# A change to a kernel

A Trainium2 kernel in Tile. Each change is traced through the code before it is run; then its result is given, and at the end why.

## The inputs

From the reference program:

~~~python
D_MODEL = 1024
BATCH = 1
SEQ = 1024
DEPTH = 1
CHUNK = 64
EPS = 1e-6
D_MIX = D_MODEL
CONV_K = 4
SSD_HEADS = 8
SSD_HEAD_DIM = 64
SSD_DIM = SSD_HEADS * SSD_HEAD_DIM
SSD_GROUPS = 2
SSD_STATE = 128
SSD_CONV_DIM = SSD_DIM + 2 * SSD_GROUPS * SSD_STATE
ATT_HEADS = 4
ATT_KV_HEADS = 2
ATT_HEAD_DIM = 64
ATT_DIM = ATT_HEADS * ATT_HEAD_DIM
ATT_KV_DIM = ATT_KV_HEADS * ATT_HEAD_DIM
WINDOW = 128
WIN_CHUNKS = WINDOW // CHUNK
GDN_HEADS = 4
GDN_HEAD_K = 64
GDN_HEAD_V = 64
GDN_KDIM = GDN_HEADS * GDN_HEAD_K
GDN_DIM = GDN_HEADS * GDN_HEAD_V
GDN_CONV_DIM = 2 * GDN_KDIM + GDN_DIM
FF = ((8 * D_MODEL // 3 + 255) // 256) * 256
IN_SIZES = (ATT_DIM, ATT_KV_DIM, ATT_KV_DIM,
            SSD_DIM, SSD_CONV_DIM, SSD_HEADS,
            GDN_CONV_DIM, GDN_DIM, GDN_HEADS, GDN_HEADS)
IN_COLS = sum(IN_SIZES)
kernel_name = "hybrid_ssd_swa_gdn_sandwich_block"
_drawn_inputs = setup_inputs
def setup_inputs(seed: int = 0) -> dict:
    key = jax.random.key(seed)
    ks = jax.random.split(key, 24)
    L = DEPTH
    def nrm(k, shape, scale):
        return jax.random.normal(k, shape, jnp.float32) * scale
    def gain(k, shape):
        return 1.0 + 0.05 * jax.random.normal(k, shape, jnp.float32)
    def dt_bias_init(k, shape):
        u = jax.random.uniform(k, shape, jnp.float32, math.log(1e-3), math.log(1e-1))
        dtv = jnp.exp(u)
        return dtv + jnp.log(-jnp.expm1(-dtv))
    def a_log_init(k, shape):
        return jnp.log(jax.random.uniform(k, shape, jnp.float32, 1.0, 16.0))
    return {
        "x": nrm(ks[0], (BATCH, SEQ, D_MODEL), 1.0),
        "pre_mix_norm": gain(ks[1], (L, D_MODEL)),
        "post_mix_norm": gain(ks[2], (L, D_MODEL)),
        "pre_ffn_norm": gain(ks[3], (L, D_MODEL)),
        "post_ffn_norm": gain(ks[4], (L, D_MODEL)),
        "w_in": nrm(ks[5], (L, D_MODEL, IN_COLS), D_MODEL ** -0.5),
        "w_out": nrm(ks[6], (L, D_MIX, D_MODEL), D_MIX ** -0.5),
        "attn_sinks": nrm(ks[7], (L, ATT_HEADS), 0.5),
        "ssd_conv_w": nrm(ks[8], (L, CONV_K, SSD_CONV_DIM), CONV_K ** -0.5),
        "ssd_conv_b": nrm(ks[9], (L, SSD_CONV_DIM), 0.01),
        "ssd_dt_bias": dt_bias_init(ks[10], (L, SSD_HEADS)),
        "ssd_A_log": a_log_init(ks[11], (L, SSD_HEADS)),
        "ssd_D": 1.0 + 0.1 * jax.random.normal(ks[12], (L, SSD_HEADS), jnp.float32),
        "ssd_norm_w": gain(ks[13], (L, SSD_DIM)),
        "gdn_conv_w": nrm(ks[14], (L, CONV_K, GDN_CONV_DIM), CONV_K ** -0.5),
        "gdn_dt_bias": dt_bias_init(ks[15], (L, GDN_HEADS)),
        "gdn_A_log": a_log_init(ks[16], (L, GDN_HEADS)),
        "gdn_norm_w": gain(ks[17], (L, GDN_HEAD_V)),
        "ffn_w_gate": nrm(ks[18], (L, D_MODEL, FF), D_MODEL ** -0.5),
        "ffn_w_up": nrm(ks[19], (L, D_MODEL, FF), D_MODEL ** -0.5),
        "ffn_w_down": nrm(ks[20], (L, FF, D_MODEL), FF ** -0.5),
    }
def setup_inputs(seed=0):
    import zlib
    import numpy as np
    out = dict(_drawn_inputs(seed))
    spreads = {}
    factors = {'attn_sinks': 64.0,
     'ssd_conv_b': 5.464,
     'gdn_dt_bias': 34.68,
     'gdn_norm_w': 3.663,
     'gdn_A_log': 8.0}
    for name, (base, spread) in spreads.items():
        noise = np.random.default_rng([zlib.crc32(name.encode()), seed]).standard_normal(out[name].shape)
        drawn = base * np.exp(spread * noise) if base else spread * noise
        out[name] = __import__('jax').numpy.asarray(drawn.astype(out[name].dtype))
    for name, factor in factors.items():
        out[name] = (out[name] * factor).astype(out[name].dtype)
    return out
~~~

## The kernel

This version passes the check below. Parts that the changes do not touch are left out, as marked.

~~~python
import math
from contextlib import ExitStack
import numpy as np
import concourse.bass as bass
import concourse.tile as tile
from concourse import mybir
F32 = mybir.dt.float32
F32R = mybir.dt.float32r
AF = mybir.ActivationFunctionType
ALU = mybir.AluOpType
PSUM = bass.MemoryType.PSUM
DRAM = bass.MemoryType.DRAM
AX = mybir.AxisListType.X
P = 128
SEQ = 1024
D = 1024
KB = D // P
HT = 512
NT = HT // P
FF = 2816
NF = FF // P
EPS = 1e-6
NEG = -1e30
GT = 4
ACTS = 17
KQS = 2
SB = 2
WC = 544
# ... lines 29 to 40 stand in the diff
O_AQ, O_AK, O_AV, O_Z, O_X, O_DT, O_G, O_GZ, O_GB, O_GA = (
    0, 256, 384, 512, 1024, 2048, 2056, 2824, 3080, 3084)
INS = ["x", "pre_mix_norm", "post_mix_norm", "pre_ffn_norm", "post_ffn_norm", "w_in", "w_out",
       "attn_sinks", "ssd_conv_w", "ssd_conv_b", "ssd_dt_bias", "ssd_A_log", "ssd_D", "ssd_norm_w",
       "gdn_conv_w", "gdn_dt_bias", "gdn_A_log", "gdn_norm_w", "ffn_w_gate", "ffn_w_up",
# ... lines 46 to 62 left out
def trunk(ctx, tc, a):
    nc = tc.nc
    dma = nc.sync.dma_start
    act = nc.scalar.activation
    vec, pool, pe = nc.vector, nc.gpsimd, nc.tensor
    stt = vec.scalar_tensor_tensor
# ... lines 69 to 81 stand in the diff
    ps_at = ph1.enter_context(tc.tile_pool(name="ps_at", bufs=2, space=PSUM))
# ... lines 83 to 88 stand in the diff
    with tc.high_priority():
        dma(cst[:, 0:128], a["consts"][:, 0:128])
    ident, upper, ones, neg_dist = cst[:, 0:128], cst[:, 128:256], cst[:, 256:384], cst[:, 384:640]
    mhalf = perm.tile([P, 8], F32, name="mhalf")
    pool.memset(mhalf, -0.5)
# ... lines 94 to 106 left out
    def load_rest():
        dma(cst[:, 128:], a["consts"][:, 128:640])
        tmp = cpool.tile([P, HT + 3], F32, tag="cb", name="ctmp")
        dma(tmp[:, 0:140], a["consts"][:, 640:780])
        act(out=ident_r, in_=ident, func=AF.Copy)
        act(out=mask_r, in_=tmp[:, 0:128], func=AF.Copy)
        act(out=sel_r, in_=tmp[0:24, 128:140], func=AF.Copy)
# ... lines 114 to 131 left out
        for nm, b0, c0 in (("gdn", 8, 0), ("gdn", 11, 384), ("ssd", 0, 0), ("ssd", 4, 512)):
            n = 3 if nm == "gdn" else 4
            cw = cpool.tile([P, HT + 3], F32, tag="cb", name=f"cw_{nm}{c0}")
            if nm == "gdn":
                pool.memset(cw[0:5, 0:n * P], 0.0)
            dma(cw[0:4, 0:n * P], a[f"{nm}_conv_w"][0][:, c0:c0 + n * P])
            if nm == "ssd":
                dma(cw[4:5, 0:n * P], a["ssd_conv_b"][:, c0:c0 + n * P])
# ... lines 140 to 142 left out
        act(out=wconv.rearrange("p b k -> p (b k)"), in_=pt[:, 0:70], func=AF.Copy, scale=0.5)
    def bc(ap, n):
        return ap[:, :, None].to_broadcast([ap.shape[0], ap.shape[1], n])
    def rsq(v, n, stream="mm"):
        r = small.tile([P, 8], F32, tag=f"rsq_{stream}", name="rsq")
        pool.tensor_tensor(r[:, 0:n], v, mhalf[:, 0:n], op=ALU.pow)
        return r[:, 0:n]
    def split_eng():
        cnt[0] += 1
        return pool if phase[0] == 1 and cnt[0] % 2 else vec
    def split_piece(name, n, width, hi, lo, fill):
        def v(t):
            return t[:, 0:n * width].rearrange("p (k c) -> p k c", k=n)
        with tc.high_priority():
            raw = wpool.tile([P, WC], F32, tag="wr", name=f"wr_{name}")
            for dst, src in fill:
                dma(v(raw)[:, :, dst:dst + src.shape[1]], src.rearrange("(k p) c -> p k c", p=P))
            act(out=v(hi), in_=v(raw), func=AF.Copy)
# ... lines 161 to 168 stand in the diff
        for k0 in range(0, kb, n0):
            n = min(n0, kb - k0)
            nm = f"{name}{k0}"
            out += split_piece(nm, n, width, *(tiles or wpair)(nm),
                               [(dst, src[k0 * P:(k0 + n) * P]) for dst, src in srcs])
        return out
    def gemm_rows(ps, hl, wp, tsl):
        for k, ((hi, lo), (whi, wlo)) in enumerate(zip(hl, wp)):
            pe.matmul(ps, hi[:, tsl], whi, start=k == 0, stop=False)
            pe.matmul(ps, hi[:, tsl], wlo, start=False, stop=False)
            pe.matmul(ps, lo[:, tsl], whi, start=False, stop=k == len(wp) - 1)
    def gemm(ps, wp, hl):
        for k, ((whi, wlo), (hi, lo)) in enumerate(zip(wp, hl)):
            pe.matmul(ps, whi, hi, start=k == 0, stop=False)
            pe.matmul(ps, whi, lo, start=False, stop=False)
            pe.matmul(ps, wlo, hi, start=False, stop=k == len(wp) - 1)
    def split_alloc(name, hp):
        return [(hp.tile([P, HT], F32R, tag="hhi", name=f"hhi_{name}{k}", bufs=KB),
                 hp.tile([P, HT], F32R, tag="hlo", name=f"hlo_{name}{k}", bufs=KB))
                for k in range(KB)]
    def split_T(name, nats, t0, out, wcols, streams=("mm",)):
        n = len(nats)
        s = slice(t0 * P, (t0 + n) * P)
        for i, k0 in enumerate(range(0, KB, NT // n)):
# ... lines 193 to 197 left out
            for e in range(NT // n):
# ... lines 199 to 201 left out
                act(out=out[k][0][:, s], in_=q, func=AF.Copy, scale=w)
                stt(out=out[k][1][:, s], in0=q, scalar=w, in1=f32(out[k][0][:, s]),
                    op0=ALU.mult, op1=ALU.subtract)
    def cols_of(xt):
        return lambda k: xt[:, k * P:(k + 1) * P]
    def halves_of(o):
        return lambda k: o[k // 4][:, k % 4 * P:(k % 4 + 1) * P]
    def pair_of(xt):
        return [xt[:, 0:HT], xt[:, HT:D]]
    def rms_scale(t_nat):
        ss = small.tile([P, 2], F32, tag="ss", name="ss")
        for g in range(2):
            junk = jpool[0].tile([P, 512], mybir.dt.bfloat16, tag=jpool[1], name="junk", bufs=1)
            act(out=junk, in_=t_nat[:, g * 512:(g + 1) * 512], func=AF.Square,
                accum_out=ss[:, g:g + 1])
        return mean_rsq(ss, "mm")
    def mean_rsq(ss, name):
        v = small.tile([P, 1], F32, tag="ssv", name="ssv")
        vec.tensor_reduce(v, ss, axis=AX, op=ALU.add)
        vec.tensor_scalar(v, v, 1.0 / D, EPS, op0=ALU.mult, op1=ALU.add)
        return rsq(v, 1)
    w_in = a["w_in"][0]
    x_in = a["x"][0]
# ... lines 225 to 231 stand in the diff
    stp = ph1.enter_context(tc.tile_pool(name="stp", bufs=1))
    cpool = ph1.enter_context(tc.tile_pool(name="cpool", bufs=2))
    jpool[:] = [cpool, "junk"]
    carry = stp.tile([P, 14, 3], F32, name="carry")
    S_bd = stp.tile([P, 2, P], F32, name="S_bd")
# ... lines 237 to 239 left out
    def load_norm(h):
        def load(t):
            xt = npool.tile([P, D], F32, tag="nat", name=f"x_{h}{t}")
            r0 = h * HT + t * P
            dma(xt, x_in[r0:r0 + P])
            return xt
        xts = []
        with tc.high_priority():
            for t in range(NT):
                if h == 0 and t == 2:
                    break
                xts.append(load(t))
                if h == 0 and t == 0:
                    dma(nw8[:, 0:P], a["pre_mix_norm"][0].rearrange("(k p) -> k p", p=P))
        for t in range(len(xts), NT):
            xts.append(load(t))
        hT = split_alloc(f"a{h}", hpool)
# ... lines 257 to 259 left out
        for step in STEPS if h == 0 else (NT,):
            nats = []
            for xt in xts[t0:t0 + step]:
                r = rms_scale(xt)
                for g in range(2):
                    s = slice(g * HT, (g + 1) * HT)
                    vec.tensor_scalar(xt[:, s], xt[:, s], r, None, op0=ALU.mult)
                nats.append(cols_of(xt))
            split_T(f"a{h}", nats, t0, hT, 0, ("gd", "sd", "at", "mm") if h == 0 else ("mm",))
            t0 += step
        return hT
    def proj(h, hT, name, parts):
        wp = piece(f"{name}{h}", parts, KB)
        ps = ps_mm.tile([P, HT], F32, tag="mm", name=f"mm_{name}{h}")
        gemm(ps, wp, hT)
        return ps
    def proj_rows(h, hT, name, parts, width, evac):
        wp = piece(f"{name}{h}", parts, KB, width)
        for t in range(NT):
            ps = ps_mm.tile([P, HT], F32, tag="mm", name=f"mm_{name}{h}{t}")
            gemm_rows(ps[:, 0:width], hT, wp, slice(t * P, (t + 1) * P))
            evac(t, ps)
    def conv_block(h, hT, name, col, b, out):
        ps = proj(h, hT, name, [(0, w_in[:, col:col + P])])
# ... lines 284 to 288 left out
        act(out=cb[:, 3:], in_=ps, func=AF.Copy)
# ... lines 290 to 292 left out
        act(out=u, in_=ps, func=AF.Identity, scale=wconv[:, b, 3:4], bias=wconv[:, b, 4:5])
        for i in (2, 1, 0):
            stt(out=u, in0=cb[:, i:i + HT], scalar=wconv[:, b, i:i + 1], in1=u,
# ... lines 296 to 298 left out
        stt(out=out, in0=th, scalar=1.0, in1=u, op0=ALU.add, op1=ALU.mult)
    def gate_rows(h, hT, name, parts, width, more=None):
        out = [ablk(f"{name}{h}{i}") for i in range(2)]
        tiles = [out[t // 2][:, t % 2 * 256:(t % 2 + 1) * 256] for t in range(NT)]
        def evac(t, ps):
            th = cpool.tile([P, HT + 3], F32, tag="cb", name=f"gth_{name}{h}{t}")[:, 0:256]
            act(out=th, in_=ps[:, 0:256], func=AF.Tanh, scale=0.5)
            stt(out=tiles[t], in0=th, scalar=1.0, in1=ps[:, 0:256], op0=ALU.add, op1=ALU.mult)
            if more is not None:
                more(t, ps)
        proj_rows(h, hT, name, parts, width, evac)
        return tiles
    def ablk(name):
        return apool.tile([P, HT], F32, tag="act", name=name)
    def decay_block(h, hT):
        dtn = hsm.tile([P, NT, 16], F32, tag="dtn", name=f"dtn{h}", bufs=1)
        gz = gate_rows(h, hT, "gz", [(0, w_in[:, O_GZ:O_GZ + 264]), (264, w_in[:, O_DT:O_DT + 8])], 272,
                       lambda t, ps: act(out=dtn[:, t, :], in_=ps[:, 256:272], func=AF.Copy))
        def sm(name, c=12, dt=F32):
            return hsm.tile([P, NT, c], dt, tag=name, name=f"{name}{h}")
        def tmp(name):
            return hsm.tile([P, NT, 12], F32, tag=name, name=f"{name}{h}", bufs=1)
        y = tmp("y")
        vec.tensor_tensor(y, dtn[:, :, 4:16], row12[:, 0:1, :].to_broadcast([P, NT, 12]), op=ALU.add)
        beta = sm("beta", 4)
        act(out=beta, in_=dtn[:, :, 0:4], func=AF.Tanh, scale=0.5)
        vec.tensor_scalar(beta, beta, 1.0, 0.5, op0=ALU.add, op1=ALU.mult)
        ay = tmp("ay")
        stt(out=ay, in0=y, scalar=-1.0, in1=y, op0=ALU.mult, op1=ALU.max)
        e = tmp("e")
        act(out=e, in_=ay, func=AF.Exp, scale=-1.0)
        d = tmp("d")
        vec.tensor_scalar(d, e, 2.0, None, op0=ALU.add)
        vec.reciprocal(d, d)
        s = tmp("s")
        vec.tensor_tensor(s, e, d, op=ALU.mult)
        z = tmp("z")
        vec.tensor_tensor(z, s, s, op=ALU.mult)
        q = tmp("q")
        vec.tensor_scalar(q, z, 1.0 / 19.0, None, op0=ALU.mult)
        for n in (17, 15, 13, 11, 9, 7, 5, 3):
            stt(out=q, in0=q, scalar=1.0 / n, in1=z, op0=ALU.add, op1=ALU.mult)
        stt(out=q, in0=q, scalar=1.0, in1=s, op0=ALU.add, op1=ALU.mult)
        vec.tensor_scalar(y, y, 0.0, None, op0=ALU.max)
        sp = sm("sp")
        stt(out=sp, in0=q, scalar=2.0, in1=y, op0=ALU.mult, op1=ALU.add)
        da = tmp("da")
        stt(out=da, in0=sp, scalar=-1.0, in1=arow[:, None, :].to_broadcast([P, NT, 12]),
# ... lines 347 to 359 left out
        vec.tensor_tensor(dec, tot3, cs, op=ALU.subtract)
# ... lines 361 to 366 left out
        p2 = mx(f"tp_cs{h}", "gd")
# ... lines 368 to 402 left out
        vec.tensor_reduce(ssq, sq, axis=AX, op=ALU.add)
        vec.tensor_scalar(ssq, ssq, EPS, None, op0=ALU.add)
# ... lines 405 to 448 left out
    def gdn_inv(gs, vd, i):
# ... lines 450 to 461 left out
        T2 = mp([P, 8, 32], "T2")
# ... lines 463 to 468 left out
        p1 = mx(f"lx{n}", "gd")
        x1 = p1[:, 0:256].rearrange("p (h c) -> p h c", h=8)
        X = mp([P, 8, 32], "X32")
        for A in (0, 64):
            B = A + 32
# ... lines 474 to 476 left out
        p2 = mx(f"lv{n}", "gd")
# ... lines 478 to 482 left out
        for A in (64, 0):
            B = A + 32
# ... lines 485 to 487 left out
        p3 = mx(f"lX{n}", "gd")
# ... lines 489 to 492 left out
        p4 = mx(f"lV{n}", "gd")
        v3 = p4.rearrange("p (h c) -> p h c", h=8)
# ... lines 495 to 499 left out
    def gdn_scan(g, vT):
        n, t, tsl, sc, kq = g["n"], g["t"], g["tsl"], g["sc"], g["kq"]
        first = g["h"] == 0 and t == 0
# ... lines 503 to 554 left out
        vec.tensor_reduce(s4, sq, axis=AX, op=ALU.add)
        rq2 = small.tile([P, 4], F32, tag="grq2", name=f"grq2{n}")
        pool.tensor_tensor(rq2, g["rq"], g["rq"], op=ALU.mult)
        vec.tensor_tensor(s4, s4, rq2, op=ALU.mult)
# ... lines 559 to 562 left out
        vec.tensor_tensor(oo, oo, bc(cm, 64), op=ALU.mult)
        pool.tensor_tensor(oo, oo, gz, op=ALU.mult)
        dma(mixd[g["h"] * NT + t][:, 768:1024], oo.rearrange("p h d -> p (h d)"))
    def ssd_tile(h, t, g, sc, xT, BT, CT, z):
        n = f"{h}{t}{g}"
        first, last = h == 0 and t == 0, h == 1 and t == NT - 1
        tsl = slice(t * P, (t + 1) * P)
        hs, as_ = slice(4 * g, 4 * g + 4), slice(4 * g + 4, 4 * g + 8)
        def s256(tag, bufs=SB):
# ... lines 572 to 608 left out
        vec.tensor_tensor(y, yd, xd, op=ALU.add)
        vec.tensor_tensor(y, y, v4(z), op=ALU.mult)
        ss = small.tile([P, 1], F32, tag="sss", name=f"sss{n}")
# ... lines 612 to 614 left out
        vec.tensor_scalar(y, y, r, None, op0=ALU.mult)
        dma(mixd[h * NT + t][:, 256 + g * 256:512 + g * 256], y.rearrange("p h d -> p (h d)"))
    def att_tile(h, t, kv, aq, ak, av, prev):
        n = f"{h}{t}{kv}"
        first = h == 0 and t == 0
# ... lines 620 to 623 left out
        def s2(tag):
            return small.tile([P, 2], F32, tag=tag, name=f"{tag}{n}", bufs=2)
# ... lines 626 to 640 left out
        m, nm, es, sm = s2("am"), s2("anm"), s2("aes"), s2("asm")
        vec.tensor_reduce(m, sc_[:, :, k0:], axis=AX, op=ALU.max)
        stt(out=m, in0=m, scalar=0.125, in1=sinks[:, hs], op0=ALU.mult, op1=ALU.max)
# ... lines 644 to 649 left out
        vec.tensor_tensor(sm, sm, es, op=ALU.add)
        vec.reciprocal(sm, sm)
        pT = mpool.tile([P, 2, 2, P], F32, tag="apT", name=f"apT{n}")
        kts = [1] if first else [0, 1]
# ... lines 654 to 657 left out
        act(out=pT[:, kts[0]:], in_=pp[:, kts[0]:], func=AF.Copy)
# ... lines 659 to 671 left out
        dma(mixd[h * NT + t][:, kv * P:(kv + 1) * P], o.rearrange("p h d -> p (h d)"))
    att_prev = [None]
    cols = lambda c: w_in[:, c:c + P]
    def half(h, hT, order):
# ... lines 676 to 684 left out
        def values():
            vT = st["v"] = []
            for b in range(2):
                vT.append(ablk(f"gv{h}{b}"))
# ... lines 689 to 693 left out
        def ssd_blocks(g):
            blk = st[g] = {}
            for nm, b in (("B", 4 + g), ("C", 6 + g), ("x0", 2 * g), ("x1", 2 * g + 1)):
                blk[nm] = ablk(f"{nm}{h}{g}")
                conv_block(h, hT, f"{nm}{g}", O_X + b * P, b, blk[nm])
            blk["z"] = gate_rows(h, hT, f"z{g}",
                                 [(0, w_in[:, O_Z + g * 256:O_Z + (g + 1) * 256])], 256)
        def ssd(g, t):
            blk = st[g]
            ssd_tile(h, t, g, st["sc"], (blk["x0"], blk["x1"]), blk["B"], blk["C"], blk["z"][t])
        def att_blocks():
            aq = []
            for b in range(2):
                ps = proj(h, hT, f"aq{b}", [(0, w_in[:, b * 64:b * 64 + 64]),
                                            (64, w_in[:, 128 + b * 64:192 + b * 64])])
                aq.append(ablk(f"aq{h}{b}"))
                act(out=aq[b], in_=ps, func=AF.Copy)
            ps = proj(h, hT, "ak", [(0, cols(O_AK))])
            ak = ablk(f"ak{h}")
            act(out=ak, in_=ps, func=AF.Copy)
            ps = proj(h, hT, "av", [(0, cols(O_AV))])
            avT = cpool.tile([P, HT + 3], F32, tag="cb", name=f"avT{h}")[:, 0:HT]
            act(out=avT, in_=ps, func=AF.Copy)
# ... lines 717 to 720 left out
            act(out=av, in_=ps.rearrange("p (t c) -> p t c", t=NT), func=AF.Copy)
# ... lines 722 to 729 left out
        steps = dict(K=keys, V=values, G=scan, S=ssd_blocks, s=ssd, A=att_blocks, a=att, N=after)
        for step in order.split():
            steps[step[0]](*[int(c) for c in step[1:]])
        return st.get("next")
    def block(name, h, mT, hT, gw, ntile, wtiles, otile, rows, pair, streams):
        step = 2 if pair else NT
        for t0 in range(0, NT, step):
            nats = []
            for t in range(t0, t0 + step):
                mt = ntile(f"mixn{h}{t}")
                for e in range(2):
                    dma(mt[e], mixd[h * NT + t][:, e * HT:(e + 1) * HT])
                nats.append(halves_of(mt))
            split_T(f"m{h}", nats, t0, mT, 16, streams[:1])
        rows = rows()
        ng = D // gw
        o = [[] for _ in range(NT)]
        ss = [small.tile([P, ng], F32, tag=f"oss{ng}", name=f"oss{h}{t}", bufs=NT) for t in range(NT)]
        for g in range(ng):
            c0 = g * gw
            wp = piece(f"wo{h}{g}", [(0, a["w_out"][0][:, c0:c0 + gw])], KB, gw, wtiles)
            for t in range(NT):
                r0 = h * NT + t
                if g == ng - 1:
                    xt = npool.tile([P, D], F32, tag="nat", name=f"res{h}{t}")
                    dma(xt, x_in[r0 * P:(r0 + 1) * P])
                ps = ps_mm.tile([P, HT], F32, tag="mm", name=f"mm_o{h}{g}{t}")[:, 0:gw]
                gemm_rows(ps, mT, wp, slice(t * P, (t + 1) * P))
                if c0 % HT == 0:
                    o[t].append(otile(f"o{h}{g}{t}", t, c0 // HT))
                q = slice(c0 % HT, c0 % HT + gw)
                vec.tensor_tensor(o[t][-1][:, q], ps, rows[c0 // HT][:, q], op=ALU.mult)
                junk = jpool[0].tile([P, 512], mybir.dt.bfloat16, tag=jpool[1], name="junko", bufs=1)
                act(out=junk[:, 0:gw], in_=ps, func=AF.Square, accum_out=ss[t][:, g:g + 1])
                if g < ng - 1:
                    continue
                r = mean_rsq(ss[t], name)
# ... lines 767 to 773 stand in the diff
                    if e < SC:
                        act(out=o[t][e], in_=src, func=AF.Copy, scale=r)
                    else:
                        vec.tensor_scalar(o[t][e], src, r, None, op0=ALU.mult)
                if t % 2:
                    split_T(f"f{h}", [halves_of(o[t - 1]), halves_of(o[t])], t - 1, hT, 8, streams[1:])
        return hT
    def norm_rows(src, tiles):
        for g in range(2):
            dma(tiles[g], src[:, g * HT:(g + 1) * HT].to_broadcast([P, HT]))
        return tiles
    hT = load_norm(0)
    load_rest()
    hT = half(0, hT, ORD[0])
    half(1, hT, ORD[1])
    mT = split_alloc("m0", hpool)
    mT_h0 = block("o0", 0, mT, mT, 256, lambda nm: pair_of(npool.tile([P, D], F32, tag="nat", name=nm)), wpair, lambda nm, t, g: ablk(nm),
# ... lines 791 to 829 stand in the diff
        turn[0] += 1
        whi, wlo = wt
        for k, (hi, lo) in enumerate(hb[blk]):
            s = slice(k * P, (k + 1) * P)
            pe.matmul(ps, whi[:, s], hi, start=k == 0, stop=False)
            pe.matmul(ps, whi[:, s], lo, start=False, stop=False)
            pe.matmul(ps, wlo[:, s], hi, start=False, stop=k == KH - 1)
        return ps
    def keep(nm, ps):
# ... lines 839 to 992 stand in the diff
        nprod[0] += 1
# ... lines 994 to 1002 stand in the diff
            (ah, al), (bh, bl) = parts[i]
            s = slice(j * P, (j + 1) * P)
            pe.matmul(ps[j], ah[:, s], bh, start=i == 0, stop=False)
            pe.matmul(ps[j], ah[:, s], bl, start=False, stop=False)
# ... lines 1007 to 1048 stand in the diff
            act(out=dst[j], in_=ps, func=AF.Copy)
# ... lines 1050 to 1072 stand in the diff
        r = mean_rsq(sums[t], f"f{t}")
# ... lines 1074 to 1094 stand in the diff
    nc = bacc.Bacc("TRN2", target_bir_lowering=False, num_devices=1)
    arrays, args = {}, {}
    def add(name, arr):
        arr = np.ascontiguousarray(arr)
        arrays[f"in_{name}_dram"] = arr
        args[name] = nc.dram_tensor(f"in_{name}_dram", arr.shape, mybir.dt.from_np(arr.dtype),
# ... lines 1101 to 1109 left out
    args["out"] = nc.dram_tensor("out_0_dram", (1, SEQ, D), F32, kind="ExternalOutput").ap()
    with tile.TileContext(nc, schedule_with_timeline_sim=True) as tc:
        with ExitStack() as ctx:
            trunk(ctx, tc, args)
    r = run_bass_kernel_spmd(nc, [arrays], core_ids=[0])
    return r.results[0]["out_0_dram"]
~~~

## The check

Each version is built for the chip and then run in the instruction-level simulator with its race detector on. The run must end, and the outputs must be finite and agree with the reference within bounds. A version can fail by a data race, a semaphore race, a deadlock, NaN or inf, wrong values, a read of memory that it has not written, or a refusal by the build. The simulator fills memory that was never written with NaN and refuses most reads of bytes that still belong to an earlier tile. Tile gives a tile its slot at its first write; tiles of one tag take their slots in the order in which the code first writes them, while other ready work may be reordered; a deadlock over slots is found when the kernel is built.

## Change 1, to the kernel above

~~~diff
--- before.py
+++ after.py
@@ -29,12 +29,11 @@
 ORD = ("K V G0 G1 G2 G3 S0 s00 s01 s02 s03 S1 s10 s11 s12 s13 A N a0 a1 a2 a3",
        "K V G0 G1 G2 G3 S0 s00 s01 s02 s03 S1 s10 s11 s12 s13 A a0 a1 a2 a3")
 STEPS = (1, 1, 2)
-EARLY = 2
-WS = 8
+EARLY = 3
+WS = 6
 BIG = 40
 TMP = 14
 RAW = 4
-WS1 = 6
 SC = 1
 CG = P // (GT * 16)
 CW = 32 // CG
@@ -69,13 +68,13 @@
     def f32(ap):
         return ap.bitcast(F32)
     perm = ctx.enter_context(tc.tile_pool(name="perm", bufs=1))
-    wsp = [None]
     hpool = ctx.enter_context(tc.tile_pool(name="hpool", bufs=1))
     small = ctx.enter_context(tc.tile_pool(name="small", bufs=3))
     dpool = ctx.enter_context(tc.tile_pool(name="dpool", bufs=1, space=DRAM))
     ps_mm = ctx.enter_context(tc.tile_pool(name="ps_mm", bufs=2, space=PSUM))
+    wpool = ctx.enter_context(tc.tile_pool(name="wpool", bufs=3))
+    wsp = ctx.enter_context(tc.tile_pool(name="wsp", bufs=WS))
     ph1 = ExitStack()
-    wpool = ph1.enter_context(tc.tile_pool(name="wpool", bufs=3))
     npool = ph1.enter_context(tc.tile_pool(name="npool", bufs=4))
     ps_gd = ph1.enter_context(tc.tile_pool(name="ps_gd", bufs=2, space=PSUM))
     ps_sd = ph1.enter_context(tc.tile_pool(name="ps_sd", bufs=2, space=PSUM))
@@ -83,6 +82,7 @@
     banks = {"mm": ps_mm, "gd": ps_gd, "sd": ps_sd, "at": ps_at}
     jpool = [None, None]
     phase, cnt = [1], [0]
+    out_dma = nc.scalar.dma_start
     def mx(name, stream="mm"):
         return banks[stream].tile([P, 512], F32, tag=stream, name=name)
     cst = perm.tile([P, 640], F32, name="cst")
@@ -161,8 +161,7 @@
             split_eng().tensor_tensor(v(lo), v(raw), f32(v(hi)), op=ALU.subtract)
         return [(v(hi)[:, k], v(lo)[:, k]) for k in range(n)]
     def wpair(name):
-        return [wsp[0].tile([P, WC if phase[0] == 1 else 512], F32R, tag=tg, name=f"{tg}_{name}")
-                for tg in ("wh", "wl")]
+        return [wsp.tile([P, WC], F32R, tag=tg, name=f"{tg}_{name}") for tg in ("wh", "wl")]
     def piece(name, srcs, kb, width=P, tiles=None):
         out = []
         n0 = WC // width
@@ -225,7 +224,6 @@
     mixd = [dpool.tile([P, D], F32, name=f"mixd{t}") for t in range(2 * NT)]
     x1d = [dpool.tile([P, D], F32, name=f"x1d{t}") for t in range(2 * NT)]
     apool = ph1.enter_context(tc.tile_pool(name="apool", bufs=ACTS))
-    wsp[0] = ph1.enter_context(tc.tile_pool(name="wsp1", bufs=WS1))
     kqpool = ph1.enter_context(tc.tile_pool(name="kqpool", bufs=KQS))
     hsm = ph1.enter_context(tc.tile_pool(name="hsm", bufs=2))
     mpool = ph1.enter_context(tc.tile_pool(name="mpool", bufs=1))
@@ -767,7 +765,7 @@
                 for e in range(2):
                     s = slice(e * 512, (e + 1) * 512)
                     stt(out=xt[:, s], in0=o[t][e], scalar=r, in1=xt[:, s], op0=ALU.mult, op1=ALU.add)
-                dma(x1d[r0], xt)
+                out_dma(x1d[r0], xt)
                 r = rms_scale(xt)
                 for e in range(2):
                     src = xt[:, e * HT:(e + 1) * HT]
@@ -791,39 +789,35 @@
                 lambda: norm_rows(a["post_mix_norm"], [cpool.tile([P, HT + 3], F32, tag="cb", name=f"pm_row0{g}")[:, 0:HT]
                                           for g in range(2)]), False, ("mm", "sd", "at"))
     ph1.close()
+    phase[0] = 2
+    ph2t = ctx.enter_context(tc.tile_pool(name="ph2t", bufs=1, reuse_waits="tile"))
     ph2 = ctx.enter_context(tc.tile_pool(name="ph2", bufs=1, reuse_waits="tile"))
     banks["tp"] = ctx.enter_context(tc.tile_pool(name="ps_tp", bufs=2, space=PSUM, reuse_waits="tile"))
     banks["f"] = ctx.enter_context(tc.tile_pool(name="ps_f", bufs=4, space=PSUM, reuse_waits="tile"))
-    jpool[:] = [ph2, "junk"]
+    jpool[:] = [ph2t, "junk"]
     wg, wu, wd = a["ffn_w_gate"][0], a["ffn_w_up"][0], a["ffn_w_down"][0]
     out = a["out"][0]
     NP = NF // 2
     KH = KB // 2
+    add, sub, mul = ALU.add, ALU.subtract, ALU.mult
+    tt = vec.tensor_tensor
     def big(nm, dt=F32R):
         return ph2.tile([P, HT], dt, tag="big", name=nm, bufs=BIG)
     def tmp(nm):
-        return ph2.tile([P, HT], F32, tag="tmp", name=nm, bufs=TMP)
+        return ph2t.tile([P, HT], F32, tag="tmp", name=nm, bufs=TMP)
+    def raw(nm, dt=F32):
+        return ph2t.tile([P, D], dt, tag="raw", name=nm, bufs=RAW)
     def nat(nm):
-        return ph2.tile([P, D], F32, tag="nat", name=nm, bufs=2)
-    def raw(nm):
-        return ph2.tile([P, D], F32, tag="raw", name=nm, bufs=RAW)
-    def wtile(nm):
-        return [ph2.tile([P, HT], F32R, tag=tg, name=f"{tg}_{nm}", bufs=WS) for tg in ("wh", "wl")]
+        return ph2t.tile([P, D], F32, tag="nat", name=nm, bufs=2)
     def split(nm, v, tiles=None):
-        hi, lo = tiles or wtile(nm)
+        hi, lo = tiles or [t[:, 0:HT] for t in wpair(nm)]
         shape = lambda t: t.rearrange("p (k c) -> p k c", k=v.shape[1]) if len(v.shape) == 3 else t
         act(out=shape(hi), in_=v, func=AF.Copy)
-        vec.tensor_tensor(shape(lo), v, f32(shape(hi)), op=ALU.subtract)
+        tt(shape(lo), v, f32(shape(hi)), op=sub)
         return hi, lo
-    fd = [[dpool.tile([P, HT], F32, name=f"fd{f}{h}") for h in range(2)] for f in range(NF)]
+    fd = [[dpool.tile([P, HT], F32, name=f"fd{i}{n}") for n in range(7)] for i in range(NP)]
+    early_d = [[dpool.tile([P, HT], F32, name=f"es{i}{n}") for n in range(2)] for i in range(EARLY)]
     hb = {"11": mT_h0[0:KH], "21": mT_h0[KH:KB]}
-    def ffn_load(nm, w, i):
-        R = [raw(f"{nm}r{i}{e}") for e in range(2)]
-        v = [r.rearrange("p (k c) -> p k c", k=KH) for r in R]
-        with tc.high_priority():
-            for e in range(2):
-                dma(v[e], w[e * HT:(e + 1) * HT, i * 256:(i + 1) * 256].rearrange("(k p) c -> p k c", p=P))
-        return {"11": v[0][:, :, 0:P], "21": v[0][:, :, P:256], "12": v[1][:, :, 0:P], "22": v[1][:, :, P:256]}
     turn = [0]
     def prod(nm, wt, blk):
         ps = mx(nm, ("f", "tp", "f", "mm")[turn[0] % 4])
@@ -839,154 +833,171 @@
         t = tmp(nm)
         act(out=t, in_=ps, func=AF.Copy)
         return t
-    def ffn_early(nm, w, i):
+    def ffn_early(nm, w, i, e):
         n = f"{nm}{i}"
-        A = {}
+        parts = []
+        for h, b in enumerate(("11", "12")):
+            q = tmp(f"{n}q{h}").rearrange("p (k c) -> p k c", k=KH)
+            dma(q, w[h * HT:(h + 1) * HT, i * 256:i * 256 + P].rearrange("(k p) c -> p k c", p=P))
+            t = raw(f"{n}w{h}", F32R)
+            parts.append(split(f"{n}_{b}", q, (t[:, 0:HT], t[:, HT:D])))
+        s1 = keep(f"{n}s1", prod(f"{n}p1", parts[0], "11"))
+        out_dma(early_d[i][e], s1)
+        c11 = tmp(f"{n}c11")
+        tt(c11, prod(f"{n}p2", parts[1], "21"), s1, op=add)
+        return c11
+    def ffn_pair(nm, w, i, e):
+        n = f"{nm}{i}"
+        R = [raw(f"{n}r{h}") for h in range(2)]
+        v = [r.rearrange("p (k c) -> p k c", k=KH) for r in R]
+        first = i >= EARLY
+        s1 = tmp(f"{n}s1")
         with tc.high_priority():
-            for e, b in enumerate(("11", "12")):
-                A[b] = tmp(f"{n}q{e}").rearrange("p (k c) -> p k c", k=KH)
-                dma(A[b], w[e * HT:(e + 1) * HT, i * 256:i * 256 + P].rearrange("(k p) c -> p k c", p=P))
-            w1, w2 = split(f"{n}_11", A["11"]), split(f"{n}_12", A["12"])
-        s1 = keep(f"{n}s1", prod(f"{n}p1", w1, "11"))
-        c11 = tmp(f"{n}c11")
-        vec.tensor_tensor(c11, prod(f"{n}p2", w2, "21"), s1, op=ALU.add)
-        return c11, s1
-    def ffn_pair(nm, w, i, s1=None):
-        n = f"{nm}{i}"
-        A = ffn_load(nm, w, i)
-        t3 = tmp(f"{n}t3")
-        v3 = t3.rearrange("p (k c) -> p k c", k=KH)
-        first = s1 is None
-        with tc.high_priority():
-            w1 = split(f"{n}_11", A["11"]) if first else None
-            pool.tensor_tensor(v3, A["11"], A["21"], op=ALU.subtract)
-            pool.tensor_tensor(A["21"], A["21"], A["22"], op=ALU.add)
-            w5 = split(f"{n}_S1", A["21"])
+            for h in range(2):
+                dma(v[h], w[h * HT:(h + 1) * HT, i * 256:(i + 1) * 256].rearrange("(k p) c -> p k c", p=P))
+            if not first:
+                dma(s1, early_d[i][e])
+            a11, a21, a12, a22 = v[0][:, :, 0:P], v[0][:, :, P:256], v[1][:, :, 0:P], v[1][:, :, P:256]
+            v3 = tmp(f"{n}t3").rearrange("p (k c) -> p k c", k=KH)
+            w1 = split(f"{n}_11", a11) if first else None
+            tt(v3, a11, a21, op=sub)
+            tt(a21, a21, a22, op=add)
+            w5 = split(f"{n}_S1", a21)
             w7 = split(f"{n}_S3", v3)
-            pool.tensor_tensor(A["11"], A["21"], A["11"], op=ALU.subtract)
-            w6 = split(f"{n}_S2", A["11"])
-            w2 = split(f"{n}_12", A["12"]) if first else None
-            pool.tensor_tensor(A["12"], A["12"], A["11"], op=ALU.subtract)
-            w3 = split(f"{n}_S4", A["12"])
-            w4 = split(f"{n}_22", A["22"])
+            tt(a11, a21, a11, op=sub)
+            w6 = split(f"{n}_S2", a11)
+            w2 = split(f"{n}_12", a12) if first else None
+            tt(a12, a12, a11, op=sub)
+            w3 = split(f"{n}_S4", a12)
+            w4 = split(f"{n}_22", a22)
         if first:
-            s1 = keep(f"{n}s1", prod(f"{n}p1", w1, "11"))
+            act(out=s1, in_=prod(f"{n}p1", w1, "11"), func=AF.Copy)
         s5 = keep(f"{n}s5", prod(f"{n}p5", w5, "T1"))
         s7 = keep(f"{n}s7", prod(f"{n}p7", w7, "T3"))
         p6 = prod(f"{n}p6", w6, "T2")
         u = tmp(f"{n}u") if first else s1
-        vec.tensor_tensor(u, p6, s1, op=ALU.add)
-        pool.tensor_tensor(s7, s7, u, op=ALU.add)
-        pool.tensor_tensor(u, u, s5, op=ALU.add)
-        pool.tensor_tensor(s5, s7, s5, op=ALU.add)
+        tt(u, p6, s1, op=add)
+        tt(s7, s7, u, op=add)
+        tt(u, u, s5, op=add)
+        tt(s5, s7, s5, op=add)
         if first:
-            vec.tensor_tensor(s1, prod(f"{n}p2", w2, "21"), s1, op=ALU.add)
-        vec.tensor_tensor(u, prod(f"{n}p3", w3, "22"), u, op=ALU.add)
-        vec.tensor_tensor(s7, prod(f"{n}p4", w4, "T4"), s7, op=ALU.add)
+            tt(s1, prod(f"{n}p2", w2, "21"), s1, op=add)
+        tt(u, prod(f"{n}p3", w3, "22"), u, op=add)
+        tt(s7, prod(f"{n}p4", w4, "T4"), s7, op=add)
         return [s1 if first else None, u, s7, s5]
     def silu(t):
         if t is not None:
             act(out=t, in_=t, func=AF.Silu)
         return t
-    def gated(i, blk, g, u):
-        if g is not None:
-            vec.tensor_tensor(g, g, u, op=ALU.mult)
-            dma(fd[2 * i + blk // 2][blk % 2], g)
-    early = []
-    for i in range(EARLY):
-        g, sg = ffn_early("fg", wg, i)
-        silu(g)
-        u, su = ffn_early("fu", wu, i)
-        gated(i, 0, g, u)
-        early.append((sg, su))
     nats = []
     for t in range(NT):
         mt = [big(f"mixn1{t}{e}", F32) for e in range(2)]
-        for e in range(2):
-            dma(mt[e], mixd[NT + t][:, e * HT:(e + 1) * HT])
+        with tc.high_priority():
+            for e in range(2):
+                dma(mt[e], mixd[NT + t][:, e * HT:(e + 1) * HT])
         nats.append(halves_of(mt))
     mT = [(big(f"mhi{k}"), big(f"mlo{k}")) for k in range(KB)]
     for t0 in (0, 2):
         split_T("m1", nats[t0:t0 + 2], t0, mT, 16, ("tp", "mm"))
-    pm = norm_rows(a["post_mix_norm"], [ph2.tile([P, HT], F32, tag=f"row{g}", name=f"pm_row1{g}") for g in range(2)])
+    pm = norm_rows(a["post_mix_norm"], [ph2t.tile([P, HT], F32, tag=f"row{g}", name=f"pm_row1{g}") for g in range(2)])
+    GW = 256
+    ng = D // GW
     o = [[] for _ in range(NT)]
-    ss = [small.tile([P, 2], F32, tag="oss", name=f"oss1{t}", bufs=NT) for t in range(NT)]
-    for g in range(2):
-        wp = []
-        for k in range(KB):
-            r = tmp(f"wr_wo1{g}{k}")
-            with tc.high_priority():
-                dma(r, a["w_out"][0][k * P:(k + 1) * P, g * HT:(g + 1) * HT])
-                wp.append(split(f"wo1{g}{k}", r))
+    ss = [small.tile([P, ng], F32, tag=f"oss{ng}", name=f"oss1{t}", bufs=NT) for t in range(NT)]
+    for g in range(ng):
+        c0 = g * GW
+        wp = piece(f"wo1{g}", [(0, a["w_out"][0][:, c0:c0 + GW])], KB, GW)
         for t in range(NT):
-            if g == 1:
+            if g == ng - 1:
                 xt = nat(f"res1{t}")
                 dma(xt, x_in[(NT + t) * P:(NT + t + 1) * P])
-            ps = ps_mm.tile([P, HT], F32, tag="mm", name=f"mm_o1{g}{t}")
+            ps = ps_mm.tile([P, HT], F32, tag="mm", name=f"mm_o1{g}{t}")[:, 0:GW]
             gemm_rows(ps, mT, wp, slice(t * P, (t + 1) * P))
-            o[t].append(big(f"o1{g}{t}", F32))
-            vec.tensor_tensor(o[t][g], ps, pm[g], op=ALU.mult)
-            junk = ph2.tile([P, 512], mybir.dt.bfloat16, tag="junk", name="junko", bufs=1)
-            act(out=junk, in_=ps, func=AF.Square, accum_out=ss[t][:, g:g + 1])
-            if g == 0:
+            if c0 % HT == 0:
+                o[t].append(big(f"o1{g}{t}", F32))
+            q = slice(c0 % HT, c0 % HT + GW)
+            tt(o[t][-1][:, q], ps, pm[c0 // HT][:, q], op=mul)
+            junk = ph2t.tile([P, 512], mybir.dt.bfloat16, tag="junk", name="junko", bufs=1)
+            act(out=junk[:, 0:GW], in_=ps, func=AF.Square, accum_out=ss[t][:, g:g + 1])
+            if g < ng - 1:
                 continue
             r = mean_rsq(ss[t], "o1")
             for e in range(2):
                 s = slice(e * 512, (e + 1) * 512)
-                stt(out=xt[:, s], in0=o[t][e], scalar=r, in1=xt[:, s], op0=ALU.mult, op1=ALU.add)
-            dma(x1d[NT + t], xt)
+                stt(out=xt[:, s], in0=o[t][e], scalar=r, in1=xt[:, s], op0=mul, op1=add)
+            out_dma(x1d[NT + t], xt)
             r = rms_scale(xt)
             act(out=o[t][0], in_=xt[:, 0:HT], func=AF.Copy, scale=r)
-            vec.tensor_scalar(o[t][1], xt[:, HT:D], r, None, op0=ALU.mult)
+            vec.tensor_scalar(o[t][1], xt[:, HT:D], r, None, op0=mul)
     for n in ("22", "T1", "T2", "T3", "T4"):
         hb[n] = []
+    def put(n, k, v):
+        hb[n].append(split(f"{n}{k}", v, (big(f"hhi_{n}{k}"), big(f"hlo_{n}{k}"))))
+    f0, f1, t3 = [], [], []
     for k in range(KH):
-        f0 = [tmp(f"hf{e}{k}") for e in range(2)]
+        f0.append([big(f"hf{e}{k}", F32) for e in range(2)])
         for e in range(2):
             hi, lo = hb[("11", "21")[e]][k]
-            pool.tensor_tensor(f0[e], f32(hi), f32(lo), op=ALU.add)
-        f1 = []
+            tt(f0[k][e], f32(hi), f32(lo), op=add)
+    for k in range(KH):
+        f1.append([])
         for e in range(2):
             p = mx(f"tp_f{e}{k}", "tp")
             for t in range(NT):
                 pe.transpose(p[:, t * P:(t + 1) * P], o[t][e][:, k * P:(k + 1) * P], ident)
             w = ncol[:, 8 + e * KH + k:9 + e * KH + k]
-            f1.append(tmp(f"h1{e}{k}"))
-            act(out=f1[e], in_=p, func=AF.Copy, scale=w)
-        def put(n, v):
-            hb[n].append(split(f"{n}{k}", v, (big(f"hhi_{n}{k}"), big(f"hlo_{n}{k}"))))
-        put("22", f1[1])
-        t3 = tmp(f"hT3{k}")
-        vec.tensor_tensor(t3, f1[1], f1[0], op=ALU.subtract)
-        vec.tensor_tensor(f1[0], f1[0], f0[0], op=ALU.subtract)
-        put("T1", f1[0])
-        put("T3", t3)
-        vec.tensor_tensor(f1[1], f1[1], f1[0], op=ALU.subtract)
-        put("T2", f1[1])
-        pool.tensor_tensor(f0[1], f0[1], f1[1], op=ALU.subtract)
-        put("T4", f0[1])
+            f1[k].append(big(f"h1{e}{k}", F32))
+            act(out=f1[k][e], in_=p, func=AF.Copy, scale=w)
+        tt(f0[k][0], f1[k][0], f0[k][0], op=sub)
+        put("T1", k, f0[k][0])
+    for k in range(KH):
+        tt(f1[k][0], f1[k][1], f1[k][0], op=sub)
+        put("T3", k, f1[k][0])
+    for k in range(KH):
+        tt(f0[k][0], f1[k][1], f0[k][0], op=sub)
+        put("T2", k, f0[k][0])
+    for k in range(KH):
+        put("22", k, f1[k][1])
+    for k in range(KH):
+        tt(f0[k][1], f0[k][1], f0[k][0], op=sub)
+        put("T4", k, f0[k][1])
+    for i in range(EARLY):
+        g = silu(ffn_early("fg", wg, i, 0))
+        tt(g, g, ffn_early("fu", wu, i, 1), op=mul)
+        out_dma(fd[i][0], g)
     for i in range(NP):
-        sg, su = early[i] if i < EARLY else (None, None)
-        g = [silu(t) for t in ffn_pair("fg", wg, i, sg)]
-        u = ffn_pair("fu", wu, i, su)
-        for blk in range(4):
-            gated(i, blk, g[blk], u[blk])
-    pf_row = norm_rows(a["post_ffn_norm"], [ph2.tile([P, HT], F32, tag=f"row{g}", name=f"pf_row{g}") for g in range(2)])
+        g = [silu(t) for t in ffn_pair("fg", wg, i, 0)]
+        u = ffn_pair("fu", wu, i, 1)
+        if g[0] is None:
+            g[0] = u[0] = tmp(f"f11_{i}")
+            dma(g[0], fd[i][0])
+            u[0] = tmp(f"fS3_{i}")
+        else:
+            tt(g[0], g[0], u[0], op=mul)
+            out_dma(fd[i][0], g[0])
+        for blk in range(1, 4):
+            tt(g[blk], g[blk], u[blk], op=mul)
+        x11, x21, x12, x22 = g
+        out_dma(fd[i][1], x12)
+        out_dma(fd[i][2], x22)
+        tt(u[1], x21, x22, op=add)
+        out_dma(fd[i][3], u[1])
+        tt(u[0], x11, x21, op=sub)
+        out_dma(fd[i][5], u[0])
+        tt(u[2], u[1], x11, op=sub)
+        out_dma(fd[i][4], u[2])
+        tt(u[3], x12, u[2], op=sub)
+        out_dma(fd[i][6], u[3])
+    pf_row = norm_rows(a["post_ffn_norm"], [ph2t.tile([P, HT], F32, tag=f"row{g}", name=f"pf_row{g}") for g in range(2)])
     F2 = range(NP)
-    def ftile(tok, fh, i, dst):
-        dma(dst, fd[fh * NP + i][tok])
-        return dst
-    def wtil(fh, g, i, dst):
-        r0 = (fh * NP + i) * P
+    def wtil(e, g, i, dst):
+        r0 = (2 * i + e) * P
         dma(dst, wd[r0:r0 + P, g * HT:(g + 1) * HT])
         return dst
     def xtile(nm, i):
-        return hpool.tile([P, HT], F32, tag=("hhi", "hlo")[i >= KB], name=f"{nm}{i}", bufs=KB)
-    def rawt(nm, i):
-        return raw(f"{nm}{i}")[:, 0:HT]
-    X1 = X2 = Y1 = Y2 = None
+        return hpool.tile([P, HT], F32, tag=("hhi", "hlo")[i % 2], name=f"{nm}{i}", bufs=KB)
     nprod = [0]
-    def down(nm, pair, evict):
+    def down(nm, n, wfun, evict):
         ps = [mx(f"mm_{nm}{j}", "f") if nprod[0] % 2 == 0 else mx(f"mm_{nm}{j}", ("mm", "tp")[j % 2])
               for j in range(NT)]
         last = nprod[0] == 6
@@ -994,9 +1005,11 @@
         parts = []
         for i in F2:
             with tc.high_priority():
-                va, vb = pair(i)
-                parts.append((split(f"{nm}A{i}", va), split(f"{nm}B{i}", vb)))
-        cut = NP - 4 if last else NP
+                va = xtile(f"{nm}x", i)
+                dma(va, fd[i][n])
+                pa = split(f"{nm}A{i}", va)
+                parts.append((pa, split(f"{nm}B{i}", wfun(i))))
+        cut = NP - 3 if last else NP
         order = [(i, j) for i in range(cut) for j in range(NT)]
         order += [(i, j) for j in range(NT) for i in range(cut, NP)]
         for i, j in order:
@@ -1007,42 +1020,33 @@
             pe.matmul(ps[j], al[:, s], bh, start=False, stop=i == NP - 1)
             if i == NP - 1:
                 evict(j, ps[j])
-    X1, X2, Y1, Y2 = [None] * NP, [None] * NP, [None] * NP, [None] * NP
+    Y1, Y2 = [None] * NP, [None] * NP
     s1, s7, s5, u2 = [[None] * NT for _ in range(4)]
-    def p1(i):
-        X1[i] = ftile(0, 0, i, xtile("xa", i))
+    def rawt(nm, i):
+        return raw(f"{nm}{i}")[:, 0:HT]
+    def w1(i):
         Y1[i] = wtil(0, 0, i, big(f"ya{i}", F32))
-        return X1[i], Y1[i]
-    def p7(i):
-        X2[i] = ftile(1, 0, i, big(f"xb{i}", F32))
+        return Y1[i]
+    def w7(i):
         Y2[i] = wtil(0, 1, i, big(f"yb{i}", F32))
         w = wtil(1, 1, i, rawt("w22a", i))
-        ta = tmp(f"dS3{i}")
-        pool.tensor_tensor(ta, X1[i], X2[i], op=ALU.subtract)
-        vec.tensor_tensor(w, w, Y2[i], op=ALU.subtract)
-        return ta, w
-    def p5(i):
-        w = ftile(1, 1, i, rawt("f22a", i))
-        pool.tensor_tensor(X2[i], X2[i], w, op=ALU.add)
-        vec.tensor_tensor(Y2[i], Y2[i], Y1[i], op=ALU.subtract)
-        return X2[i], Y2[i]
-    def p6(i):
+        tt(w, w, Y2[i], op=sub)
+        return w
+    def w5(i):
+        tt(Y2[i], Y2[i], Y1[i], op=sub)
+        return Y2[i]
+    def w6(i):
         w = wtil(1, 1, i, rawt("w22b", i))
-        pool.tensor_tensor(X2[i], X2[i], X1[i], op=ALU.subtract)
-        vec.tensor_tensor(Y2[i], w, Y2[i], op=ALU.subtract)
-        return X2[i], Y2[i]
-    def p2(i):
-        X1[i] = ftile(0, 1, i, xtile("xc", i))
+        tt(Y2[i], w, Y2[i], op=sub)
+        return Y2[i]
+    def w2(i):
         Y1[i] = wtil(1, 0, i, big(f"yc{i}", F32))
-        return X1[i], Y1[i]
-    def p4(i):
-        w = ftile(1, 1, i, rawt("f22b", i))
-        vec.tensor_tensor(Y2[i], Y1[i], Y2[i], op=ALU.subtract)
-        return w, Y2[i]
-    def p3(i):
-        w = wtil(1, 1, i, rawt("w22c", i))
-        pool.tensor_tensor(X1[i], X1[i], X2[i], op=ALU.subtract)
-        return X1[i], w
+        return Y1[i]
+    def w4(i):
+        tt(Y2[i], Y1[i], Y2[i], op=sub)
+        return Y2[i]
+    def w3(i):
+        return wtil(1, 1, i, rawt("w22c", i))
     def copy_to(dst, alloc, nm):
         def evict(j, ps):
             dst[j] = alloc(f"{nm}{j}")
@@ -1050,23 +1054,22 @@
         return evict
     def e6(j, ps):
         u2[j] = tmp(f"du{j}")
-        vec.tensor_tensor(u2[j], ps, s1[j], op=ALU.add)
-        pool.tensor_tensor(s7[j], s7[j], u2[j], op=ALU.add)
-        pool.tensor_tensor(u2[j], u2[j], s5[j], op=ALU.add)
-        vec.tensor_tensor(s5[j], s7[j], s5[j], op=ALU.add)
-    def add_to(dst, then=None):
+        tt(u2[j], ps, s1[j], op=add)
+        tt(s7[j], s7[j], u2[j], op=add)
+        tt(u2[j], u2[j], s5[j], op=add)
+        tt(s5[j], s7[j], s5[j], op=add)
+    def add_to(dst, then):
         def evict(j, ps):
-            vec.tensor_tensor(dst[j], ps, dst[j], op=ALU.add)
-            if then:
-                then(j)
+            tt(dst[j], ps, dst[j], op=add)
+            then(j)
         return evict
     sums = {}
     def square(t, g, v):
         if t not in sums:
             sums[t] = small.tile([P, 2], F32, tag="fss", name=f"fss{t}", bufs=2 * NT)
-        junk = ph2.tile([P, 512], mybir.dt.bfloat16, tag="junk", name="junkf", bufs=1)
+        junk = ph2t.tile([P, 512], mybir.dt.bfloat16, tag="junk", name="junkf", bufs=1)
         act(out=junk, in_=v, func=AF.Square, accum_out=sums[t][:, g:g + 1])
-        vec.tensor_tensor(v, v, pf_row[g], op=ALU.mult)
+        tt(v, v, pf_row[g], op=mul)
     def finish(t, parts):
         xt = nat(f"resf{t}")
         dma(xt, x1d[t])
@@ -1074,21 +1077,21 @@
         rows = out[t * P:(t + 1) * P]
         for g in range(2):
             s = slice(g * 512, (g + 1) * 512)
-            stt(out=xt[:, s], in0=parts[g], scalar=r, in1=xt[:, s], op0=ALU.mult, op1=ALU.add)
+            stt(out=xt[:, s], in0=parts[g], scalar=r, in1=xt[:, s], op0=mul, op1=add)
         for c in [slice(0, D)] if t != NT - 1 else [slice(0, HT), slice(HT, D)]:
             dma(rows[:, c], xt[:, c])
     def last_of(t, g, v, parts):
         square(t, g, v)
         finish(t, parts)
-    down("p1", p1, copy_to(s1, lambda nm: hpool.tile([P, HT], F32, tag="hlo", name=nm, bufs=KB), "ds1"))
-    down("p7", p7, copy_to(s7, lambda nm: big(nm, F32), "ds7"))
-    down("p5", p5, copy_to(s5, tmp, "ds5"))
-    down("p6", p6, e6)
+    down("p1", 0, w1, copy_to(s1, tmp, "ds1"))
+    down("p7", 5, w7, copy_to(s7, lambda nm: big(nm, F32), "ds7"))
+    down("p5", 3, w5, copy_to(s5, lambda nm: big(nm, F32), "ds5"))
+    down("p6", 4, w6, e6)
     for j in range(NT):
         square(NT + j, 1, s5[j])
-    down("p2", p2, add_to(s1, lambda j: square(j, 0, s1[j])))
-    down("p4", p4, add_to(s7, lambda j: last_of(NT + j, 0, s7[j], (s7[j], s5[j]))))
-    down("p3", p3, add_to(u2, lambda j: last_of(j, 1, u2[j], (s1[j], u2[j]))))
+    down("p2", 1, w2, add_to(s1, lambda j: square(j, 0, s1[j])))
+    down("p4", 2, w4, add_to(s7, lambda j: last_of(NT + j, 0, s7[j], (s7[j], s5[j]))))
+    down("p3", 6, w3, add_to(u2, lambda j: last_of(j, 1, u2[j], (s1[j], u2[j]))))
 def kernel(**inputs):
     import concourse.bacc as bacc
     from concourse.bass_utils import run_bass_kernel_spmd
~~~

### Trace

1. Diff, hunk by hunk.
 - Constants: EARLY 2→3, WS 8→6, WS1 removed. BIG 40, TMP 14, RAW 4 stay.
 - `wpool` and `wsp` (tags wr, wh, wl) leave `ph1` and live throughout.
 - `out_dma = nc.scalar.dma_start`; it stores `x1d`.
 - `wpair` always uses [P, WC] tiles.
 - `wsp1` pool removed.
 - After `ph1.close()`: `phase[0] = 2`; new pool `ph2t` holds tmp, raw, nat, rows and junk; `ph2` holds only tag big.
 - `fd` becomes 11×7 DRAM tiles; new `early_d` 3×2; `ffn_load` removed.
 - `ffn_early` and `ffn_pair` rewritten; elementwise work moves from GpSimd to VectorE.
 - Out-projection goes by 256 columns through `piece`.
 - `f0` and `f1` move from tag tmp to tag big; the `put` calls are regrouped.
 - The early products move after the puts. The pair loop stores the seven left operands.
 - `down` loads one of those operands per product; weight functions and evictions follow.

2. Space. Phase 1 still has 3×2176 (wr) and 12×2176 (wh, wl); only the pool order differs. Phase 2, listed pools, bytes per partition.
 - Before: hpool 32768, big 81920, tmp 28672, raw 16384, nat 8192, wh/wl 16×2048=32768, rows 4096, junk 1024. Total 205824.
 - After: the same except wh/wl 12×2176=26112 plus wr 6528. Total 205696.
 - perm is unchanged, and `small` loses tag oss, since `oss4` already exists from `block`. The sum falls by 128 bytes, so space gives no new refusal.

3. Operands. Does any new instruction take two PSUM inputs, or PSUM on GpSimd? `tt(u, p6, s1)`, `tt(c11, prod(...), s1)` and `tt(dst[j], ps, dst[j])` each have one PSUM input on VectorE, the limit the Trainium skill's PSUM page states. All inputs start at partition 0. `act(out=s1, in_=prod(...))` is legal on ScalarE. `split_eng` returns `vec` once `phase[0]` is 2, also legal.

4. Out-projection. `n0 = 544 // 256 = 2`, so each g makes 4 pairs of wh/wl; 6 slots hold a whole g, and the next g takes two more, then waits for the matmuls of the previous one. Those matmuls need only mm banks and the four wh/wl pairs already held, so this progresses. `oss4` has 4 columns and `mean_rsq` reduces all of them; columns g=0..3 are all written.

5. Algebra of the down stage. `ffn_pair` returns (f0,tok0), (f0,tok1), (f1,tok0), (f1,tok1), unpacked as `x11, x21, x12, x22`. Stored: [3]=x21+x22, [5]=x11−x21, [4]=[3]−x11, [6]=x12−[4]. `w7` gives B22−B12, `w5` B12−B11, `w6` B22−(B12−B11), `w4` B21−that; calls use n=0,5,3,4,1,2,6. The row `(2 * i + e) * P` agrees with columns `i * 256` and `+P`. The values match the seven-product scheme, so no wrong value arises here.

6. DRAM. `fd{i}{n}` names do not collide, because n is one digit (fd10 against fd100). For i<3, `fd[i][0]` and `early_d[i][e]` are written by `out_dma` in the early loop, which the code places before the pairs that read them. They are pool tiles, so Tile's dependency tracking orders the scalar-queue store and the sync-queue load with a semaphore.

7. Tag big, 40 slots. Out-projection: mixn1 takes 8, mhi/mlo 16, o1 8, total 32. `f0` takes 8 more: `[big(f"hf{e}{k}", F32) for e in range(2)]` for k=0..3, reaching 40 even if nothing had been freed.

8. First and middle trips of the new groups. Per k: `f1[k].append(big(f"h1{e}{k}", F32))` twice and `put("T1", k, f0[k][0])`, where `put` takes `big(f"hhi_{n}{k}"), big(f"hlo_{n}{k}")`. By then mixn1 (8) and mT (16) can go, after `split_T` and the gemms. After the last transposes o1 goes too. Live: f0 8, f1 8, T1 8 = 24. T3 adds 8 = 32, then the four `f1[k][0]` are dead: 28. T2 adds 8 = 36.

9. The "22" group. Each k adds 2 and then frees `f1[k][1]`: 36→38→37→39→38→40→39. At k=3, hi reaches 40 and lo wants a 41st. Is this already a deadlock? Not by itself: `tt(f0[k][1], f0[k][1], f0[k][0], op=sub)` from the T4 loop needs no new slot and its inputs are ready. Ready work may be reordered, so it can run and release the four `f0[k][0]`. That place closes on a schedule that lets it pass.

10. The last group. After "22" and the four subtractions: T1, T3, T2 and 22 hold 32, and `f0[0..3][1]` hold 4, total 36. `put("T4", k, f0[k][1])`:
 - k=0: +2 = 38, −1 = 37.
 - k=1: 39, then 38.
 - k=2: 40, then 39.
 - k=3: hi takes slot 40. Then `tt(shape(lo), v, f32(shape(hi)), op=sub)` needs a slot for lo while it reads `v = f0[3][1]`.
 Live at that instant: 32 + 6 + hi + `f0[3][1]` = 40, all full. `f0[3][1]` can be released only after that same `tt`, its last reader.

11. Can some other big tile be released first? The finished set is five names × 4 k × 2 = 40, the whole tag, and all are read in every `ffn_pair` through `hb`. T1's last reader is `p5` of "fu" at i=10. Reaching it requires passing i=0, where `prod(f"{n}p4", w4, "T4")` reads the missing lo at k=3. Could p5, p7, p6 and p3 of all pairs run ahead of p4? Each pair's `w4` holds a wh and a wl slot until p4 runs, and there are 6 of each; each pair also keeps its s7 in tmp until p4 (14 slots). The run-ahead stops within the first few of 22 calls. T1, T2, T3 and 22 therefore stay live.

12. Could `f0[3][1]` be released otherwise, or lo share it? lo is its own tile, `big(f"hlo_{n}{k}")`, so no in-place reuse. hb "11" and "21" are `mT_h0` in `hpool` and do not affect tag big. In the old code the sources `f0`, `f1`, `t3` were `tmp` tiles, so the 40 hb tiles fitted exactly with no source among them. `reuse_waits="tile"` is printed, but it does not add a slot to `bufs=BIG`.

13. Weighing. Space falls, operands are legal, the algebra holds and the DRAM round trips are ordered by tracked tiles. Tag big needs 41 slots at T4's last lo on every schedule, because the needed slot waits on an instruction that itself waits for the slot. This should be met when the kernel is built, before any value is simulated. The forecast is a deadlock over slots.

Verdict before the run: it deadlocks (chance of passing: 4 in 100).

### Result

The version deadlocked.

~~~text
DeadlockException: Deadlock detected!
Tile resf6_12654 (needed by I-12655, InstDMACopy from kernel.py::1075) is waiting for a slot of tag 'nat' of pool 'ph2t' (bufs=2); all of that tag's slots are held by resf4_12620, resf5_12637.
Tile hlo_T43_7536 (needed by I-7538, InstTensorTensor from kernel.py::816) is waiting for a slot of tag 'big' of pool 'ph2' (bufs=40); all of that tag's slots are held by hf13_7384, hhi_220_7503, hhi_221_7507, hhi_222_7511, hhi_223_7515, hhi_T10_7402, hhi_T11_7421, hhi_T12_7440, hhi_T13_7459, hhi_T20_7484, hhi_T21_7489, hhi_T22_7494, hhi_T23_7499, hhi_T30_7464, hhi_T31_7469, hhi_T32_7474, hhi_T33_7479, hhi_T40_7520, hhi_T41_7525, hhi_T42_7530, hhi_T43_7535, hlo_220_7504, hlo_221_7508, hlo_222_7512, hlo_223_7516, hlo_T10_7403, hlo_T11_7422, hlo_T12_7441, hlo_T13_7460, hlo_T20_7485, hlo_T21_7490 [cut]
Tile p1x0_10919 (needed by I-10920, InstDMACopy from kernel.py::1009) is waiting for a slot of tag 'hhi' of pool 'hpool' (bufs=8); all of that tag's slots are held by hhi_m00_5710, hhi_m01_5712, hhi_m02_5714, hhi_m03_5716, hhi_m04_5718, hhi_m05_5720, hhi_m06_5722, hhi_m07_5724.
Tile p1x1_10931 (needed by I-10932, InstDMACopy from kernel.py::1009) is waiting for a slot of tag 'hlo' of pool 'hpool' (bufs=8); all of that tag's slots are held by hlo_m00_5711, hlo_m01_5713, hlo_m02_5715, hlo_m03_5717, hlo_m04_5719, hlo_m05_5721, hlo_m06_5723, hlo_m07_5725.
Tile fu2t3_8371 (needed by I-8372, InstTensorTensor from kernel.py::863) is waiting for a slot of tag 'tmp' of pool 'ph2t' (bufs=14); all of that tag's slots are held by f11_0_8009, f11_1_8240, fg0s7_7853, fg1s7_8084, fg2s1_8258, fg2s5_8300, fg2s7_8315, fu0s1_7905, fu0s5_7947, fu0s7_7962, fu1s1_8136, fu1s5_8178, fu1s7_8193, fu2s1_8367.
Tile fu3r0_8633 (needed by I-8636, InstDMACopy from kernel.py::857) is waiting for a slot of tag 'raw' of pool 'ph2t' (bufs=4); all of that tag's slots are held by fg3r0_8487, fg3r1_8488, fu2r0_8365, fu2r1_8366.
[cut]
~~~

## Trying a fix

Steps 10 and 11 found this fault: hlo_T43 is the 41st tile of tag 'big' (bufs=40), and holder hf13 is f0[3][1], which the waiting I-7538 reads. The T4 sources must leave that tag; tag 'tmp' has room there. The message's list is cut.

~~~diff
--- before.py
+++ after.py
@@ -957,9 +957,11 @@
         tt(f0[k][0], f1[k][1], f0[k][0], op=sub)
         put("T2", k, f0[k][0])
+    t4 = [tmp(f"hT4{k}") for k in range(KH)]
+    for k in range(KH):
+        tt(t4[k], f0[k][1], f0[k][0], op=sub)
     for k in range(KH):
         put("22", k, f1[k][1])
     for k in range(KH):
-        tt(f0[k][1], f0[k][1], f0[k][0], op=sub)
-        put("T4", k, f0[k][1])
+        put("T4", k, t4[k])
     for i in range(EARLY):
         g = silu(ffn_early("fg", wg, i, 0))
~~~

The four subtractions free all eight f0 tiles: T1, T2, T3 and f1[k][1] leave 28 of 40. The 22 group peaks at 33 and T4 ends at exactly 40 with no source in the tag. Four of 14 tmp slots are held briefly, and no byte is added. The main risk is a second fault behind the first: seven weight splits against six slots in a full pair, or the down stage, whose last three steps need all six. Chance of passing: 77 in 100.

The patched version passed the check.

The pass bears out the count for `big` and shows that neither risk named in the forecast stops the build. The patch cures the fault for the check; it was not run on a chip. It gives up only the `big` place of the T4 sources and their subtraction beside each `put`. The 22 group, whose last lo wanted a 41st slot until the subtractions ran, is eased by the same lines.

## Why change 1 failed

The deciding rule is that an SBUF tile needs one of its tag's `bufs` slots and keeps it until its last use, here its last reader, has run. It comes from the code and the message. Before the change the sources of the splits were `tmp` tiles, so the forty finished tiles of tag `big` competed with none of them.

On a chip. The build stops while the instructions are being ordered, so no program exists and nothing reaches a chip.

The trace in hindsight. The forecast was right, and steps 10 and 11 decided it. Step 9's open question, whether the "22" group could get past its own 41st tile, is settled by the message: the tile it names in `big` belongs to T4, so the early T4 subtractions had released slots. Step 11's run-ahead estimate is roughly borne out: the printed `tmp` and `raw` waits stand at `fu2t3` and `fu3r0`, in the sixth and eighth of the 22 calls. The patched version leaves `BIG` at 40, and moving the last sources out of the tag was enough to pass.

To carry over. When a change moves temporary source tiles into the tag of the long-lived tiles split from them, count that tag at the last split with the source still live, since the final lo tile needs its slot before the source's last reader can run.
